# A change to a kernel

A Trainium2 kernel in raw Bass. Each change is traced through the code before it is run; then its result is given, and at the end why.

## The inputs

From the reference program:

~~~python
D_MODEL = 1024
BATCH = 1
SEQ = 256
DEPTH = 2
N_MEM = 256
D_MIX = D_MODEL
CONV_HEADS = 4
CONV_DIM = D_MIX // 4
CONV_WIDTH = 3
REC_HEADS = 4
REC_DIM = D_MIX // 2
REC_HEAD_DIM = REC_DIM // REC_HEADS
REC_EXPAND = 128
REC_FDIM = REC_HEADS * REC_EXPAND
CHUNK = 64
POOL_DIM = D_MIX - CONV_DIM - REC_DIM
POOL_WINDOWS = (2, 4, 8, 16)
POOL_GROUP = POOL_DIM // len(POOL_WINDOWS)
D_IN = 3 * CONV_DIM + 2 * REC_FDIM + 2 * REC_DIM + POOL_DIM
CA_HEADS = 4
CA_HEAD_DIM = D_MODEL // CA_HEADS
D_FF = 2816
ALPHA = (2.0 * DEPTH) ** 0.25
BETA = (8.0 * DEPTH) ** -0.25
LN_EPS = 1e-5
RMS_EPS = 1e-6
GRID_W = 64
CTX_LEN = 256
N_MIXERS = 2
N_HEADS = 8
N_KV_HEADS = 2
HEAD_DIM = D_MODEL // N_HEADS
KV_REP = N_HEADS // N_KV_HEADS
QKV_DIM = (N_HEADS + 2 * N_KV_HEADS) * HEAD_DIM
Q_BLOCK = 128
WINDOW = 128
ROPE_THETA = 10000.0
NEG_INF = -1e30
N_WINDOW_LAYERS = DEPTH // N_MIXERS
PEER_HEADS = 8
PEER_TOPK = 16
N_KEYS = 128
N_EXPERTS = N_KEYS * N_KEYS
PEER_QDIM = 256
def setup_inputs(seed=0):
    out = dict(first_inputs(seed))
    for name, value in second_inputs(seed + 1).items():
        if name != "x":
            out[name + "_2"] = value
    return out
def setup_inputs(seed=0):
    import zlib
    import numpy as np
    out = dict(_drawn_inputs(seed))
    spreads = {}
    factors = {'rec_norm_g': 8.0,
     'pool_scale': 7.025,
     'norm1_gain_2': 8.0,
     'norm2_gain_2': 4.326,
     'q_norm_gain_2': 8.0,
     'k_norm_gain_2': 8.0,
     'attn_sinks_2': 8.0}
    for name, (base, spread) in spreads.items():
        noise = np.random.default_rng([zlib.crc32(name.encode()), seed]).standard_normal(out[name].shape)
        drawn = base * np.exp(spread * noise) if base else spread * noise
        out[name] = __import__('jax').numpy.asarray(drawn.astype(out[name].dtype))
    for name, factor in factors.items():
        out[name] = (out[name] * factor).astype(out[name].dtype)
    return out
~~~

## The kernel

This version passes the check below. Parts that the changes do not touch are left out, as marked.

~~~python
from contextlib import ExitStack, contextmanager
import numpy as np
import concourse.bass as bass
from concourse import mybir
F32 = mybir.dt.float32
BF16 = mybir.dt.bfloat16
U32 = mybir.dt.uint32
U8 = mybir.dt.uint8
ALU = mybir.AluOpType
ACT = mybir.ActivationFunctionType
AX = mybir.AxisListType.X
P = 128
D = 1024
KT = D // P
T = 256
NB = T // P
# ... lines 17 to 29 left out
N_KEYS = 128
N_EXPERTS = N_KEYS * N_KEYS
PEER_H = 8
TOPK = 16
SLOTS = PEER_H * TOPK
LOWEST = -3.0e38
NEG = -1e30
WR = 4
# ... lines 38 to 43 stand in the diff
TURN_SLOTS = 2 * GR
FT_SLOTS = TURN_SLOTS // FT_STEP
HEAD_SLOTS = GR
# ... lines 47 to 49 left out
LATE_DOTS = SLOTS - FF_SLOTS - EARLY_DOTS - 8 * LEVEL_DOTS
MIX_SUMS = 8, 16, 16
assert sum(MIX_SUMS) + FF_SLOTS == SLOTS and LATE_DOTS % TURN_SLOTS == 0
CONSTS = dict(ident=128, mean_d=128, rot=128, cos=256, sin=256, rcount=512, restart=256,
              iota=16)
# ... lines 55 to 57 left out
    at, out = 0, {}
# ... lines 59 to 63 left out
class Lane:
    def __init__(self, eng, refills=()):
        self.eng, self.refills, self.loops, self.count = eng, refills, [], {}
    def begin(self, name):
        return 0 if name in self.refills else AHEAD.get(name, 0)
    def now(self, sem, back=0):
        v = self.count.setdefault(sem.name, self.begin(sem.name)) - back
        for reg, per in self.loops:
            if per.get(sem.name):
                v = reg * per[sem.name] + v
        return v
    def skip(self, sem, by):
        self.count[sem.name] = self.count.get(sem.name, self.begin(sem.name)) + by
    def next(self, sem, by=1):
        self.skip(sem, by)
        return self.now(sem)
    def adds(self, sem, by=1):
        self.skip(sem, by)
        return by
# ... lines 83 to 93 left out
def program(nc, a, out):
    with ExitStack() as ctx:
        def sems(names):
            return [ctx.enter_context(nc.semaphore(n)) for n in names.split()]
        (consts_in, window_in, vecs_in, masks_in, x_in, mem_in, ctx_in, subk_in) = sems(
            "consts_in window_in vecs_in masks_in x_in mem_in ctx_in subk_in")
        (chunk_done, gate_done, up_done, down_done) = sems(
            "chunk_done gate_done up_done down_done")
        (silu_done, hidden_done, resid_done, mean_done, centred_done, square_done, var_done, std_done,
         scaled_done, h_done) = sems(
            "silu_done hidden_done resid_done mean_done centred_done square_done var_done std_done "
            "scaled_done h_done")
        (layer_vecs, lb_max, lb_exp, eps_set, zeros_set) = sems(
            "layer_vecs lb_max lb_exp eps_set zeros_set")
        (z_done, f_done, log_done, decay_done, exp_done, qk_done, level_done, level_taken, o_done,
         o_square_done, o_ms_done, o_std_done) = sems(
            "z_done f_done log_done decay_done exp_done qk_done level_done level_taken o_done o_square_done "
            "o_ms_done o_std_done")
        (pooled_sums, pool_mm_done, pooled_done, conv_done, rec_done) = sems(
            "pooled_sums pool_mm_done pooled_done conv_done rec_done")
        (cs_done, cmax_done, cexp_done, cprob_done, cpt_done, cpt_taken, co_done, co_taken) = sems(
            "cs_done cmax_done cexp_done cprob_done cpt_done cpt_taken co_done co_taken")
        (c_silu, ada_taken, ada_done, mods_done, sq2_done, ms2_done, std2_done, norm2_done, mod2_done) = sems(
            "c_silu ada_taken ada_done mods_done sq2_done ms2_done std2_done norm2_done mod2_done")
        (qkv_taken, qk_sq_done, qk_ms_done, qk_std_done, rot_done, rot_taken, roped) = sems(
# ... lines 119 to 126 stand in the diff
            "pool_pause dve_pause dve_step stored")
        weights_in = sems(" ".join(f"weights_{s}" for s in range(WR)))
        rows_in = sems(" ".join(f"rows_{s}" for s in range(GR)))
        ff_in = [sems(f"{part}_in_0 {part}_in_1") for part in ("gate", "up", "down")]
        ff_done = [gate_done, up_done, down_done]
        def sb(name, cols, dt=F32):
            return ctx.enter_context(nc.sbuf_tensor(name, [P, cols], dt))
        def view(tile, at, *dims):
            n = int(np.prod(dims))
            names = [f"d{i}" for i in range(len(dims))]
            if len(dims) == 1:
                return tile[:, at:at + n]
            return tile[:, at:at + n].rearrange(f"p ({' '.join(names)}) -> p {' '.join(names)}",
                                                **dict(zip(names[1:], dims[1:])))
# ... lines 141 to 145 left out
        h_tm = view(sb("h_tm", NB * D), 0, NB, D)
# ... lines 147 to 161 left out
        subk = view(sb("subk", L * 2 * N_KEYS), 0, L, 2, N_KEYS)
        mods = view(sb("mods", L * 48 * 2), 0, L, 48, 2)
        gains = view(sb("gains", L * 2 * 8 * 2), 0, L, 2, 8, 2)
        idx = view(sb("idx", NB * SLOTS, U32), 0, NB, SLOTS)
        idx_now = view(sb("idx_now", 2 * GR, U32), 0, 2, GR)
        gates = view(sb("gates", NB * SLOTS), 0, NB, SLOTS)
        dots = sb("dots", SLOTS)
# ... lines 169 to 174 stand in the diff
        stats = sb("stats", 64)
        lbs = sb("lbs", 32)
        arena = sb("arena", 19044)
# ... lines 178 to 180 left out
        ident, mean_d, rot = const("ident"), const("mean_d"), const("rot")
        cos, sin, restart, iota = const("cos"), const("sin"), const("restart"), const("iota")
# ... lines 183 to 207 left out
        silu = view(arena, 17444, 2, T)
        hidden = view(arena, 17956, 2, T)
# ... lines 210 to 221 stand in the diff
        pt = view(arena, 9216, 4, REP * P)
        o_t = view(arena, 11264, HEADS, T)
        pq_t = view(arena, 4096, 16, T)
        cand = view(arena, 8192, PEER_H, TOPK * TOPK)
# ... lines 226 to 232 stand in the diff
                    arena[:, 15936:16000].bitcast(U32)]
        ada_row = view(arena, 16896, 2, 512)
        ps_a = ctx.enter_context(nc.psum_tensor("ps_a", [P, 2048], F32))
        ps_b = ctx.enter_context(nc.psum_tensor("ps_b", [P, 1024], F32))
        ps_c = ctx.enter_context(nc.psum_tensor("ps_c", [P, 512], F32))
        ps_d = ctx.enter_context(nc.psum_tensor("ps_d", [P, 512], F32))
        acc_t = view(ps_a, 0, KT, T)
        block = ctx.enter_context(nc.Block())
        @block.sync
        def _(eng):
# ... lines 243 to 251 left out
            def chunk_loads(src, at, n):
                def load(s, row):
                    eng.wait_ge(chunk_done, sp.next(chunk_done))
                    eng.dma_start(wring[:, s, :], row).then_inc(weights_in[s], sp.adds(weights_in[s], 16))
                turns = n // WR
                per = {f"weights_{s}": 16 for s in range(WR)}
                if turns > 2:
                    with sp.loop(turns, chunk_done=WR, **per) as i:
                        for s in range(WR):
                            load(s, src[bass.ds(i * WR + (at + s), 1), :, :].rearrange("a p c -> (a p) c"))
                else:
                    for j in range(n):
                        load(j % WR, src[bass.ds(at + j, 1), :, :].rearrange("a p c -> (a p) c"))
            def ff_loads(tile, ft, part):
                eng.wait_ge(ff_done[part], sp.next(ff_done[part]))
# ... lines 267 to 272 stand in the diff
                                                                    down_done=FT_STEP)
            ff_layer = {k: 16 * FT for k in ff_per} | dict(gate_done=2 * FT, up_done=2 * FT, down_done=2 * FT)
            with sp.loop(L, chunk_done=MIX_CHUNKS, **{f"weights_{s}": 16 * MIX_CHUNKS // WR for s in range(WR)},
                         **ff_layer) as l:
                for w in range(2):
# ... lines 278 to 280 left out
                    if w == 0:
                        chunk_loads(a["mix_w"], l * MIX_CHUNKS, WR)
                    else:
                        chunk_loads(a["mix_w"], l * MIX_CHUNKS + (MIX_CHUNKS - WR), WR)
                    with sp.loop(FT_TURNS, **ff_turn) as i:
                        for ft in range(FT_STEP):
                            for part in range(3):
                                ff_loads(l * (2 * FT) + (w * FT + 2 + ft) + i * FT_STEP, ft, part)
# ... lines 289 to 298 stand in the diff
        @block.gpsimd
        def _(eng):
# ... lines 301 to 304 left out
            def gather(table, where):
                per = {f"rows_{s}": 32 for s in range(GR)}
                with po.loop(SLOTS // (2 * GR), row_used=2 * GR, idx_now_done=2, **per) as i:
                    for half in range(2):
                        eng.wait_ge(row_used, po.now(row_used, -1))
                        G.tensor_copy(
                            idx_now[:, half, :], where[:, bass.ds(i * (2 * GR) + half * GR, GR)]).then_inc(idx_now_done, po.adds(idx_now_done))
                        eng.wait_ge(idx_now_done, po.now(idx_now_done))
                        for s in range(GR):
                            eng.wait_ge(row_used, po.next(row_used))
                            pause()
                            G.indirect_dma_start(
                                rows[:, s, :], None, table,
                                bass.IndirectOffsetOnAxis(ap=idx_now[:, half, s:s + 1], axis=0)).then_inc(rows_in[s], po.adds(rows_in[s], 16))
            slots = dict(row_used=2 * SLOTS, idx_now_done=4 * SLOTS // (2 * GR),
                         **{f"rows_{s}": 64 * SLOTS // (2 * GR) for s in range(GR)})
            with po.loop(L, idx_done=1, **slots) as l:
                eng.wait_ge(idx_done, po.next(idx_done))
# ... lines 323 to 326 left out
            with po.loop(L, idx_done=NB, **{k: 2 * v for k, v in slots.items()}):
                for b in range(NB):
                    eng.wait_ge(idx_done, po.next(idx_done))
# ... lines 330 to 333 left out
        def _(eng):
            pe = Lane(eng)
            mm = nc.tensor.matmul
            def chunk(s):
                eng.wait_ge(weights_in[s], pe.next(weights_in[s], 16))
                return wring[:, s, :]
            def acc_groups(src, act_ready=None):
                for j in range(KT):
# ... lines 342 to 346 left out
                    ins.then_inc(chunk_done, pe.adds(chunk_done))
            def fm_group(c, bank, src, act_ready=None):
                for t in range(2):
                    w = chunk((c + t) % WR)
                    for k in range(KT):
                        if t == 0 and act_ready:
                            act_ready(k)
                        ins = mm(bank[:, t * T:(t + 1) * T], w[:, k * P:(k + 1) * P], src[:, k, :],
                                 start=k == 0, stop=k == KT - 1)
                    ins.then_inc(chunk_done, pe.adds(chunk_done))
# ... lines 357 to 412 left out
            def attention(blocks, windowed):
# ... lines 414 to 448 left out
                pe.skip(pt_taken, 2)
# ... lines 450 to 453 left out
            def peer_scores(l):
                rms()
# ... lines 456 to 474 stand in the diff
                    ins.then_inc(sc_done, pe.adds(sc_done))
                eng.wait_ge(sc_taken, pe.next(sc_taken))
            def finish():
                eng.wait_ge(pout_done, pe.next(pout_done, NB))
                for k in range(KT):
                    for b in range(NB):
                        ins = nc.tensor.transpose(acc_t[:, k, b * P:(b + 1) * P], h_tm[:, b, k * P:(k + 1) * P], ident)
                ins.then_inc(po_tm_done, pe.adds(po_tm_done))
            eng.sem_inc(chunk_done, AHEAD["chunk_done"])
# ... lines 484 to 654 left out
        def _(eng):
            ac = Lane(eng)
            def act(out, in_, func, **k):
                return nc.scalar.activation(out, in_, func, **k)
# ... lines 659 to 671 left out
            def qkv(l, groups, first_block):
                def deviation(g):
                    eng.wait_ge(qk_ms_done, ac.next(qk_ms_done))
                    act(view(arena, 9216 + 512 * g, 512), ps_a[:, (g % 2) * 512:(g % 2 + 1) * 512], ACT.Sqrt,
                        scale=D / P, bias=eps[:, 1:2]).then_inc(qk_std_done, ac.adds(qk_std_done))
                for n, g in enumerate(groups):
                    bank = ps_b[:, (g % 2) * 512:(g % 2 + 1) * 512]
                    gain = second[:, sc_["q_gain" if g < 4 else "k_gain"][0] + l:][:, 0:1]
                    eng.wait_ge(chunk_done, ac.next(chunk_done, 2))
                    act(view(arena, 9216 + 512 * g, 512), bank, ACT.Square).then_inc(qk_sq_done, ac.adds(qk_sq_done))
                    act(view(arena, 4096 + 512 * g, 512), bank, ACT.Copy, scale=gain).then_inc(
# ... lines 683 to 685 left out
                eng.wait_ge(chunk_done, ac.next(chunk_done, 2))
                act(view(vals_tile, first_block * T, 512), ps_b[:, 512:1024], ACT.Copy).then_inc(
                    qkv_taken, ac.adds(qkv_taken))
                deviation(groups[-1])
            def attention(blocks, sink):
# ... lines 691 to 700 left out
                for u in range(units):
# ... lines 702 to 704 left out
                    for j in blocks:
                        eng.wait_ge(pt_done, ac.next(pt_done))
                        act(pt[:, j, :], (ps_c, ps_d)[j % 2][:, :], ACT.Copy).then_inc(pt_taken, ac.adds(pt_taken))
# ... lines 708 to 710 left out
                    act(o_t[:, REP * g:REP * (g + 1), b * P:(b + 1) * P],
                        ps_b[:, (u % 2) * 512:(u % 2 + 1) * 512].rearrange("p (r t) -> p r t", t=P),
                        ACT.Copy).then_inc(pv_taken, ac.adds(pv_taken))
# ... lines 714 to 732 stand in the diff
            def ada():
                with ac.loop(ADA_CHUNKS // (2 * WR), chunk_done=2 * WR, ada_taken=2):
                    for half in range(2):
                        eng.wait_ge(chunk_done, ac.next(chunk_done, WR))
                        act(ada_row[0:2, half, :], ps_b[0:2, half * 512:(half + 1) * 512], ACT.Copy).then_inc(
# ... lines 738 to 758 left out
            def feed_forward():
                def tile(ft):
                    eng.wait_ge(up_done, ac.next(up_done))
                    act(
                        silu[:, ft % 2, :], ps_b[:, (ft % 2) * 512:(ft % 2) * 512 + T], ACT.Silu).then_inc(silu_done, ac.adds(silu_done))
# ... lines 764 to 877 left out
        def _(eng):
# ... lines 879 to 881 left out
            def bcast(ap, *shape):
                return ap.to_broadcast([P, *shape])
# ... lines 884 to 928 left out
            def attention(blocks, windowed):
                n = len(blocks) * P
                for u in range(NB * GROUPS):
# ... lines 932 to 944 left out
                    V.tensor_scalar(stats[:, 4:8], stats[:, 0:4], -1.0 if windowed else -SCALE, None,
                                    ALU.mult).then_inc(s_max, ve.adds(s_max))
# ... lines 947 to 949 left out
                    if windowed:
                        V.tensor_tensor(stats[:, 8:12], stats[:, 8:12], stats[:, 16:20], ALU.add).then_inc(
# ... lines 952 to 957 left out
                    V.tensor_tensor(over_sum[u % 2], bcast(ident.unsqueeze(1), REP, P),
                                    bcast(stats[:, 20:24].unsqueeze(2), REP, P), ALU.mult).then_inc(
                        s_prob, ve.adds(s_prob))
                ve.skip(pt_done, 2 * len(blocks))
            def gated_add(x, ps, l, part, who, added, ready=None):
                for k in range(KT):
                    if ready is not None and k % 2 == 0:
                        eng.wait_ge(ready, ve.next(ready, 2))
                    V.scalar_tensor_tensor(x[:, k, :], ps[:, k, :], mods[:, l, 24 * part + 16 + k, who:who + 1],
                                           x[:, k, :], ALU.mult, ALU.add).then_inc(added, ve.adds(added))
            def best_step(step, values, left, top, at):
                if step == 2:
                    return V.match_replace(left, top[:, 0:8], values, LOWEST)
                src, best = (values, slice(0, 8)) if step < 2 else (left, slice(8, 16))
                if step in (0, 3):
# ... lines 973 to 983 stand in the diff
                                bcast(halves[:, :, 1, :].unsqueeze(2), PEER_H, TOPK, TOPK),
                                ALU.add).then_inc(dve_step, ve.adds(dve_step))
                eng.wait_ge(dve_step, ve.now(dve_step))
            ID_PARTS = 5
            def expert_ids(l, b, part):
                ids = top_i.rearrange("p (h c) a -> p h c a", c=2)
                flat = [o.rearrange("p h k a -> p (h k) a") for o in onehot]
                eng.wait_ge(dve_step, ve.now(dve_step))
                if part == 0:
                    V.tensor_copy(stats[:, 0:8], top_sc[b][:, :, 0]).then_inc(dve_step, ve.adds(dve_step))
                    V.tensor_scalar(pos_u[:, SLOTS:2 * SLOTS], pos_u[:, 0:SLOTS], 4, None,
                                    ALU.logical_shift_right).then_inc(dve_step, ve.adds(dve_step))
                    V.tensor_scalar(pos_u[:, 2 * SLOTS:], pos_u[:, 0:SLOTS], 15, None,
                                    ALU.bitwise_and).then_inc(dve_step, ve.adds(dve_step))
                    eng.wait_ge(dve_step, ve.now(dve_step))
# ... lines 999 to 1010 stand in the diff
                        V.tensor_tensor(onehot[c], onehot[c], bcast(ids[:, :, c, :].unsqueeze(2), PEER_H, TOPK, TOPK),
# ... lines 1012 to 1030 stand in the diff
                    for h in range(PEER_H):
                        best_step(step, *(v[:, h, :] for v in sum_lists[b])).then_inc(dve_step, ve.adds(dve_step))
                    eng.wait_ge(dve_step, ve.now(dve_step))
                for part in range(ID_PARTS):
                    expert_ids(l, b, part)
            def gate_experts(b):
                gate = gates[:, b, :].rearrange("p (h k) -> p h k", k=TOPK)
                eng.wait_ge(top_exp, ve.next(top_exp))
                V.tensor_reduce(stats[:, 8:16], top_sc[b], AX, ALU.add).then_inc(dve_step, ve.adds(dve_step))
# ... lines 1040 to 1042 left out
                V.tensor_tensor(gate, top_sc[b], bcast(stats[:, 16:24].unsqueeze(2), PEER_H, TOPK),
                                ALU.mult).then_inc(dve_step, ve.adds(dve_step))
# ... lines 1045 to 1081 left out
            def phase_end(summing, out, acc):
                eng.wait_ge(row_used, ve.now(row_used))
                if summing:
                    V.tensor_tensor(out, acc[0], acc[1], ALU.add).then_inc(pout_done, ve.adds(pout_done))
# ... lines 1086 to 1089 left out
            def weigh(gate):
                eng.wait_ge(gelu_done, ve.next(gelu_done))
                V.tensor_tensor(wts[:, :], wts[:, :], gate, ALU.mult).then_inc(dve_step, ve.adds(dve_step))
                eng.wait_ge(dve_step, ve.now(dve_step))
            per_turn = dict(row_used=TURN_SLOTS, dve_step=1, **{f"rows_{s}": 16 * TURN_SLOTS // GR for s in range(GR)})
            def plain_turns(summing, b, at):
                with ve.loop((SLOTS - at) // TURN_SLOTS, **per_turn) as i:
                    turn_begin(summing, i, at)
                    turn_slots(summing, h_tm[:, b, :], 0, TURN_SLOTS, acc_second)
                    turn_end(summing, i, at)
            def first_block_peer(l):
# ... lines 1101 to 1107 stand in the diff
                               for t, c in zip(list_now, (512 // n, 512 // n, TOPK, TOPK))]
                        V.tensor_copy(now[0], lists[0][:, bass.ds(i * n, n), :]).then_inc(dve_step, ve.adds(dve_step))
                        for step in range(5):
                            eng.wait_ge(dve_step, ve.now(dve_step))
                            eng.sem_inc(dve_pause, 1)
                            for q in range(n):
                                best_step(step, *(t[:, q, :] for t in now)).then_inc(dve_step, ve.adds(dve_step))
# ... lines 1115 to 1146 left out
            eng.wait_ge(dve_step, ve.now(dve_step))
            V.memset(eps[:, 1:2], RMS_EPS).then_inc(eps_set, ve.adds(eps_set))
            eng.sem_inc(row_used, AHEAD["row_used"])
# ... lines 1150 to 1155 stand in the diff
            V.tensor_tensor(lbs[:, 0:4], raw[0], lbs[:, 24:28], ALU.subtract).then_inc(dve_step, ve.adds(dve_step))
            eng.wait_ge(dve_step, ve.now(dve_step))
            V.tensor_tensor(lbs[:, 4:8], raw[1], lbs[:, 24:28], ALU.subtract).then_inc(lb_max, ve.adds(lb_max))
            eng.wait_ge(lb_exp, ve.next(lb_exp))
            V.tensor_tensor(lbs[:, 16:20], lbs[:, 8:12], lbs[:, 12:16], ALU.add).then_inc(dve_step, ve.adds(dve_step))
# ... lines 1161 to 1163 left out
            for l in range(L):
                V.tensor_tensor(
                    lbs[:, 4 * l:4 * l + 4], lbs[:, 8 + 4 * l:12 + 4 * l], lbs[:, 20:24], ALU.mult).then_inc(dve_step, ve.adds(dve_step))
            eng.wait_ge(dve_step, ve.now(dve_step))
            V.tensor_tensor(lbs[:, 8:12], lbs[:, 0:4], lbs[:, 4:8], ALU.add).then_inc(dve_step, ve.adds(dve_step))
# ... lines 1169 to 1172 left out
            for l in range(L):
                V.tensor_scalar(
                    vec(first, fc, "omlb", l * n_first, 4), raw[l], -1.0, 1.0, ALU.mult, ALU.add).then_inc(dve_step, ve.adds(dve_step))
# ... lines 1176 to 1178 left out
            ve.skip(chunk_done, QKV_CHUNKS)
            qk_norm(range(5), False, 0)
            attention([0, 1], False)
            def project_out(x, l, who):
                gated_add(x, acc_t, l, 0, who, x_added, chunk_done)
# ... lines 1184 to 1190 stand in the diff
                gate_experts(b)
            modulation(1)
            eng.wait_ge(dve_step, ve.now(dve_step))
            eng.wait_ge(idx_done, ve.now(idx_done))
# ... lines 1195 to 1202 left out
            def feed_forward(h, summing):
                at = SLOTS - FF_SLOTS if summing else 0
                def tile(ft):
# ... lines 1206 to 1208 left out
                    V.scalar_tensor_tensor(
                        hidden[:, ft % 2, :], ps_b[:, (ft % 2) * 512 + T:(ft % 2 + 1) * 512], 0.5, silu[:, ft % 2, :],
                        ALU.mult, ALU.mult).then_inc(hidden_done, ve.adds(hidden_done))
# ... lines 1212 to 1224 left out
            def layer_norm(wait=0):
                for j in range(4):
                    if wait == 2 or (wait and j == 0):
                        eng.wait_ge(chunk_done, ve.next(chunk_done, wait))
                    V.scalar_tensor_tensor(
                        resid[:, 2 * j:2 * j + 2, :], x_t[:, 2 * j:2 * j + 2, :], ALPHA, acc_t[:, 2 * j:2 * j + 2, :],
                        ALU.mult, ALU.add).then_inc(resid_done, ve.adds(resid_done))
                eng.wait_ge(mean_done, ve.next(mean_done))
                eng.wait_ge(resid_done, ve.now(resid_done))
                for j in range(4):
                    V.tensor_tensor(
                        resid[:, 2 * j:2 * j + 2, :], resid[:, 2 * j:2 * j + 2, :],
                        bcast(ps_c[:, 0:T].unsqueeze(1), 2, T), ALU.subtract).then_inc(centred_done, ve.adds(centred_done))
# ... lines 1238 to 1246 left out
            with ve.loop(L, chunk_done=MIX_CHUNKS, up_done=2 * FT, silu_done=2 * FT, down_done=2 * FT, hidden_done=2 * FT,
# ... lines 1248 to 1352 left out
                for g, dst in enumerate((pool_s[0], pool_s[1], pool_s[0], pool_s[1])):
                    t, half = g // 2, slice(64 * (g % 2), 64 * (g % 2) + 64)
# ... lines 1355 to 1367 left out
                V.tensor_tensor(dec[0], view(ps_a, 1024, REC_H, T), r, ALU.mult).then_inc(dve_step, ve.adds(dve_step))
# ... lines 1369 to 1386 left out
                for b in range(NB):
                    eng.wait_ge(cs_done, ve.next(cs_done))
                    mx, neg = stats[:, 48 + 4 * b:52 + 4 * b], stats[:, 24 + 4 * b:28 + 4 * b]
                    V.tensor_reduce(
                        mx, view(ps_a, b * 1024, CA_H, T), AX, ALU.max).then_inc(dve_step, ve.adds(dve_step))
                    eng.wait_ge(dve_step, ve.now(dve_step))
                    V.tensor_scalar(neg, mx, -CA_SCALE, None, ALU.mult).then_inc(cmax_done, ve.adds(cmax_done))
                for b in range(NB):
# ... lines 1395 to 1398 left out
                    V.tensor_tensor(
                        ca_e[b], ca_e[b], bcast(stats[:, 48 + 4 * b:52 + 4 * b].unsqueeze(2), CA_H, T), ALU.mult).then_inc(cprob_done, ve.adds(cprob_done))
# ... lines 1401 to 1406 left out
            for l in range(L):
# ... lines 1408 to 1411 left out
                ve.skip(chunk_done, QKV_CHUNKS)
                qk_norm(range(5), True, T)
                attention([0, 1, 2, 3], l == 1)
# ... lines 1415 to 1421 stand in the diff
                eng.wait_ge(po_tm_done, ve.next(po_tm_done))
                gated_add(x_t, acc_t, l, 1, 0, x_final)
                eng.wait_ge(x_final, ve.now(x_final))
DVE_STEPS = 74
def shape_constants():
# ... lines 1427 to 1435 left out
    half = P // 2
    inv = np.float32(10000.0) ** (-np.arange(0, half, 2, dtype=np.float32) / np.float32(half))
    place = np.stack([t // 64, t % 64]).astype(np.float32)
# ... lines 1439 to 1462 left out
    def act(v):
        return v.T.reshape(KT, P, T).transpose(1, 0, 2)
# ... lines 1465 to 1510 left out
~~~

## The check

Each version is built for the chip and then run in the instruction-level simulator with its race detector on. The run must end, and the outputs must be finite and agree with the reference within bounds. A version can fail by a data race, a semaphore race, a deadlock, NaN or inf, wrong values, a read of memory that it has not written, or a refusal by the build. The simulator fills memory that was never written with NaN and refuses most reads of bytes that still belong to an earlier tile.

## Change 1, to the kernel above

~~~diff
--- before.py
+++ after.py
@@ -38,6 +38,7 @@
 MIX_CHUNKS = 64
 ADA_CHUNKS, QKV_CHUNKS, WO_CHUNKS, PQ_CHUNKS = 48, 12, 8, 16
 SECOND_CHUNKS = ADA_CHUNKS + QKV_CHUNKS + WO_CHUNKS + PQ_CHUNKS
+PQ_AT = SECOND_CHUNKS - PQ_CHUNKS
 GR = 8
 FT_STEP = 4
 FT_TURNS = (FT - 2) // FT_STEP
@@ -119,8 +120,8 @@
             "qkv_taken qk_sq_done qk_ms_done qk_std_done rot_done rot_taken roped")
         (s_done, s_max, sink_exp, s_exp, s_prob, pt_done, pt_taken, pv_done, pv_taken, x_added) = sems(
             "s_done s_max sink_exp s_exp s_prob pt_done pt_taken pv_done pv_taken x_added")
-        (tm_done, tm_taken, pq_taken, sc_done, sc_taken, top_ready, top_exp, idx_done) = sems(
-            "tm_done tm_taken pq_taken sc_done sc_taken top_ready top_exp idx_done")
+        (tm_done, tm_taken, pq_taken, sc_done, sc_taken, keys_used, top_ready, top_exp, idx_done) = sems(
+            "tm_done tm_taken pq_taken sc_done sc_taken keys_used top_ready top_exp idx_done")
         (idx_now_done, row_used, dots_done, gelu_done, pout_done, po_tm_done, x_final) = sems(
             "idx_now_done row_used dots_done gelu_done pout_done po_tm_done x_final")
         (pool_pause, dve_pause, dve_step, stored) = sems(
@@ -169,6 +170,7 @@
         wts = sb("wts", SLOTS)
         stage = sb("stage", TURN_SLOTS)
         zeros = sb("zeros", 512, BF16)
+        iota_b = sb("iota_b", TOPK, BF16)
         eps = sb("eps", 2)
         cond = sb("cond", 2 * KT)
         std = sb("std", T)
@@ -210,12 +212,13 @@
         sq2 = view(arena, 0, KT, T)
         probs = [view(arena, at, REP, 2 * T) for at in (0, 13312)]
         over_sum = [view(arena, 15360 + 512 * i, REP, P) for i in range(2)]
-        pscore = [view(arena, at, 2 * PEER_H, N_KEYS) for at in (0, 10240)]
+        pscore = view(arena, 0, 2 * PEER_H, N_KEYS)
         h2 = view(arena, 2048, KT, T)
-        top_i = view(arena, 2048, 2 * PEER_H, TOPK)
-        top_sc = [view(arena, 2304 + 128 * b, PEER_H, TOPK) for b in range(NB)]
-        sel = [view(arena, 2560 + 128 * i, SLOTS) for i in range(6)]
-        pos_u = arena[:, 3328:3712].bitcast(U32)
+        top_i = arena[:, 10240:10368].bitcast(BF16).rearrange("p (j k) -> p j k", k=TOPK)
+        place = [arena[:, 10368 + 64 * c:10432 + 64 * c].bitcast(BF16) for c in range(2)]
+        top_sc = [view(arena, 10496 + 128 * b, PEER_H, TOPK) for b in range(NB)]
+        sel = [view(arena, 10752 + 128 * i, SLOTS) for i in range(4)]
+        pos_u = arena[:, 11520:11904].bitcast(U32)
         qk_raw = view(arena, 4096, 10, T)
         qk_n = view(arena, 6656, 10, T)
         qk_r = view(arena, 9216, 10, T)
@@ -226,7 +229,8 @@
         top_v = view(arena, 12288, 2 * PEER_H, TOPK)
         top_iu = arena[:, 12544:12800].bitcast(U32).rearrange("p (j k) -> p j k", k=TOPK)
         cand2 = view(arena, 12800, PEER_H, TOPK * TOPK)
-        onehot = [view(arena, at, PEER_H, TOPK, TOPK) for at in (8192, 12800)]
+        onehot = [arena[:, at:at + D].bitcast(BF16).rearrange("p (h k a) -> p h k a", k=TOPK, a=TOPK)
+                  for at in (8192, 12800)]
         pscore2 = view(arena, 14848, 2 * PEER_H, N_KEYS)
         acc_second = [view(arena, 16896 + D * i, D) for i in range(2)]
         list_now = [arena[:, 14848:15360], arena[:, 15360:15872], arena[:, 15872:15936],
@@ -267,6 +271,7 @@
                 eng.dma_start(
                     fw[:, ft % 2, part, :], a["ffn"][bass.ds(tile, 1), part, :, :].rearrange("a p c -> (a p) c")).then_inc(ff_in[part][ft % 2], sp.adds(ff_in[part][ft % 2], 16))
             chunk_loads(a["second_w"], 0, SECOND_CHUNKS)
+            chunk_loads(a["second_w"], PQ_AT, PQ_CHUNKS)
             chunk_loads(a["second_w"], SECOND_CHUNKS, ADA_CHUNKS)
             ff_per = {f"{n}_in_{s}": 16 for n in ("gate", "up", "down") for s in range(2)}
             ff_turn = {k: 16 * FT_STEP // 2 for k in ff_per} | dict(gate_done=FT_STEP, up_done=FT_STEP,
@@ -289,10 +294,12 @@
                     if w == 0:
                         chunk_loads(a["mix_w"], l * MIX_CHUNKS + WR, MIX_CHUNKS - 2 * WR)
             chunk_loads(a["second_w"], ADA_CHUNKS, SECOND_CHUNKS - ADA_CHUNKS)
+            chunk_loads(a["second_w"], PQ_AT, PQ_CHUNKS)
             chunk_loads(a["second_w"], SECOND_CHUNKS + ADA_CHUNKS + 8, 4)
             eng.wait_ge(chunk_done, sp.now(chunk_done))
             eng.dma_start(window, a["window"]).then_inc(window_in, 16)
             chunk_loads(a["second_w"], SECOND_CHUNKS + ADA_CHUNKS, SECOND_CHUNKS - ADA_CHUNKS)
+            chunk_loads(a["second_w"], SECOND_CHUNKS + PQ_AT, PQ_CHUNKS)
             eng.wait_ge(x_final, sp.next(x_final, 3 * KT))
             eng.dma_start(out, x_t).then_inc(stored, 16)
             eng.wait_ge(stored, 16)
@@ -456,19 +463,25 @@
                 for k in range(KT):
                     eng.wait_ge(mod2_done, pe.next(mod2_done))
                 for b in range(NB):
-                    for k in range(KT):
-                        ins = nc.tensor.transpose(ps_a[:, b * D + k * P:b * D + (k + 1) * P],
-                                                  h2[:, k, b * P:(b + 1) * P], ident)
-                ins.then_inc(tm_done, pe.adds(tm_done))
-                for g in range(8):
-                    if g >= 2:
-                        eng.wait_ge(pq_taken, pe.next(pq_taken))
-                    fm_group(2 * g, ps_b[:, (g % 2) * 512:(g % 2 + 1) * 512], h2)
-                eng.wait_ge(pq_taken, pe.next(pq_taken, 2))
-                eng.wait_ge(tm_taken, pe.next(tm_taken))
-                for b in range(NB):
+                    for g in range(PQ_CHUNKS // WR):
+                        if g >= 2:
+                            eng.wait_ge(pq_taken, pe.next(pq_taken))
+                        for t in range(WR):
+                            w = chunk(t)
+                            for k in range(KT):
+                                ins = mm(ps_b[:, (g % 2) * 512 + t * P:(g % 2) * 512 + (t + 1) * P],
+                                         w[:, k * P:(k + 1) * P], h2[:, k, b * P:(b + 1) * P],
+                                         start=k == 0, stop=k == KT - 1)
+                            ins.then_inc(chunk_done, pe.adds(chunk_done))
+                    eng.wait_ge(pq_taken, pe.next(pq_taken, 2))
                     if b:
                         eng.wait_ge(sc_taken, pe.next(sc_taken))
+                        for c in range(NB):
+                            for k in range(KT):
+                                ins = nc.tensor.transpose(ps_a[:, c * D + k * P:c * D + (k + 1) * P],
+                                                          h2[:, k, c * P:(c + 1) * P], ident)
+                        ins.then_inc(tm_done, pe.adds(tm_done))
+                        eng.wait_ge(tm_taken, pe.next(tm_taken))
                     for j in range(2 * PEER_H):
                         ins = mm(ps_a[:, j * N_KEYS:(j + 1) * N_KEYS], pq_t[:, j, b * P:(b + 1) * P],
                                  subk[:, l, j % 2, :], start=True, stop=True)
@@ -714,19 +727,25 @@
             def peer_scores(src, l, who):
                 ac.skip(chunk_done, WO_CHUNKS)
                 rms(src, l, 1, who, x_added)
-                eng.wait_ge(tm_done, ac.next(tm_done))
-                for j in range(4):
-                    ins = act(h_tm[:, j // 2, (j % 2) * 512:(j % 2 + 1) * 512], ps_a[:, j * 512:(j + 1) * 512], ACT.Copy)
-                ins.then_inc(tm_taken, ac.adds(tm_taken))
-                for g in range(8):
-                    eng.wait_ge(chunk_done, ac.next(chunk_done, 2))
-                    act(pq_t[:, 2 * g:2 * g + 2, :],
-                                           ps_b[:, (g % 2) * 512:(g % 2 + 1) * 512], ACT.Copy).then_inc(pq_taken, ac.adds(pq_taken))
                 for b in range(NB):
+                    for g in range(PQ_CHUNKS // WR):
+                        eng.wait_ge(chunk_done, ac.next(chunk_done, WR))
+                        act(pq_t[:, WR * g:WR * (g + 1), b * P:(b + 1) * P],
+                            ps_b[:, (g % 2) * 512:(g % 2 + 1) * 512].rearrange("p (j t) -> p j t", t=P),
+                            ACT.Copy).then_inc(pq_taken, ac.adds(pq_taken))
+                    if b:
+                        eng.wait_ge(tm_done, ac.next(tm_done))
+                        for j in range(4):
+                            ins = act(h_tm[:, j // 2, (j % 2) * 512:(j % 2 + 1) * 512],
+                                      ps_a[:, j * 512:(j + 1) * 512], ACT.Copy)
+                        ins.then_inc(tm_taken, ac.adds(tm_taken))
                     eng.wait_ge(sc_done, ac.next(sc_done))
+                    if b:
+                        eng.wait_ge(keys_used, ac.next(keys_used))
                     for j in range(4):
-                        ins = act(pscore[b][:, 4 * j:4 * j + 4, :], ps_a[:, j * 512:(j + 1) * 512], ACT.Copy)
+                        ins = act(pscore[:, 4 * j:4 * j + 4, :], ps_a[:, j * 512:(j + 1) * 512], ACT.Copy)
                     ins.then_inc(sc_taken, ac.adds(sc_taken))
+                ac.skip(keys_used, 1)
             def top_exps(b):
                 eng.wait_ge(top_ready, ac.next(top_ready))
                 act(top_sc[b], top_sc[b], ACT.Exp).then_inc(top_exp, ac.adds(top_exp))
@@ -973,11 +992,12 @@
                     return V.max(top[:, best], src)
                 return V.max_index(at[:, best], top[:, best], src)
             places = pos_u[:, 0:SLOTS].rearrange("p (h k) -> p h k", k=TOPK)
-            key_lists = [(pscore[b], pscore2, top_v, top_iu) for b in range(NB)]
+            key_lists = (pscore, pscore2, top_v, top_iu)
             sum_lists = [(cand, cand2, top_sc[b], places) for b in range(NB)]
             def sums_of_best():
                 eng.wait_ge(dve_step, ve.now(dve_step))
-                V.tensor_copy(top_i, top_iu).then_inc(dve_step, ve.adds(dve_step))
+                V.tensor_copy(top_i, top_iu).then_inc(keys_used, ve.adds(keys_used))
+                eng.wait_ge(keys_used, ve.now(keys_used))
                 halves = top_v.rearrange("p (h c) a -> p h c a", c=2)
                 V.tensor_tensor(cand.rearrange("p h (a b) -> p h a b", b=TOPK),
                                 bcast(halves[:, :, 0, :].unsqueeze(3), PEER_H, TOPK, TOPK),
@@ -999,12 +1019,12 @@
                     V.tensor_tensor(top_sc[b], top_sc[b], bcast(stats[:, 0:8].unsqueeze(2), PEER_H, TOPK),
                                     ALU.subtract).then_inc(top_ready, ve.adds(top_ready))
                     for c in range(2):
-                        V.tensor_copy(sel[c], pos_u[:, (1 + c) * SLOTS:(2 + c) * SLOTS]).then_inc(
+                        V.tensor_copy(place[c], pos_u[:, (1 + c) * SLOTS:(2 + c) * SLOTS]).then_inc(
                             dve_step, ve.adds(dve_step))
                 elif part == 1:
                     for c in range(2):
-                        V.tensor_tensor(flat[c], bcast(sel[c].unsqueeze(2), SLOTS, TOPK),
-                                        bcast(iota.unsqueeze(1), SLOTS, TOPK),
+                        V.tensor_tensor(flat[c], bcast(place[c].unsqueeze(2), SLOTS, TOPK),
+                                        bcast(iota_b[:, :].unsqueeze(1), SLOTS, TOPK),
                                         ALU.is_equal).then_inc(dve_step, ve.adds(dve_step))
                 elif part == 2:
                     for c in range(2):
@@ -1012,19 +1032,19 @@
                                         ALU.mult).then_inc(dve_step, ve.adds(dve_step))
                 elif part == 3:
                     for c in range(2):
-                        V.tensor_reduce(sel[2 + c], flat[c], AX, ALU.add).then_inc(dve_step, ve.adds(dve_step))
+                        V.tensor_reduce(sel[c], flat[c], AX, ALU.add).then_inc(dve_step, ve.adds(dve_step))
                 else:
-                    V.tensor_scalar(sel[4], sel[2], float(N_KEYS), float(l * N_EXPERTS), ALU.mult,
+                    V.tensor_scalar(sel[2], sel[0], float(N_KEYS), float(l * N_EXPERTS), ALU.mult,
                                     ALU.add).then_inc(dve_step, ve.adds(dve_step))
                     eng.wait_ge(dve_step, ve.now(dve_step))
-                    V.tensor_tensor(sel[5], sel[4], sel[3], ALU.add).then_inc(dve_step, ve.adds(dve_step))
-                    eng.wait_ge(dve_step, ve.now(dve_step))
-                    V.tensor_copy(idx[:, b, :], sel[5]).then_inc(idx_done, ve.adds(idx_done))
+                    V.tensor_tensor(sel[3], sel[2], sel[1], ALU.add).then_inc(dve_step, ve.adds(dve_step))
+                    eng.wait_ge(dve_step, ve.now(dve_step))
+                    V.tensor_copy(idx[:, b, :], sel[3]).then_inc(idx_done, ve.adds(idx_done))
             def top_experts(l, b):
                 eng.wait_ge(sc_taken, ve.next(sc_taken))
                 for step in range(5):
                     for j in range(2 * PEER_H):
-                        best_step(step, *(v[:, j, :] for v in key_lists[b])).then_inc(dve_step, ve.adds(dve_step))
+                        best_step(step, *(v[:, j, :] for v in key_lists)).then_inc(dve_step, ve.adds(dve_step))
                     eng.wait_ge(dve_step, ve.now(dve_step))
                 sums_of_best()
                 for step in range(5):
@@ -1101,7 +1121,7 @@
                 h, half = h_tm[:, 0, :], SLOTS // 2
                 turns = half // TURN_SLOTS
                 eng.wait_ge(sc_taken, ve.next(sc_taken))
-                for at, n, lists in ((0, 2 * PEER_H // turns, key_lists[1]), (half, PEER_H // turns, sum_lists[1])):
+                for at, n, lists in ((0, 2 * PEER_H // turns, key_lists), (half, PEER_H // turns, sum_lists[1])):
                     with ve.loop(turns, **per_turn | dict(dve_step=4 + 5 * n)) as i:
                         turn_begin(False, i, at)
                         now = [t[:, 0:n * c].rearrange("p (j k) -> p j k", j=n)
@@ -1150,6 +1170,7 @@
             eng.sem_inc(hidden_done, AHEAD["hidden_done"])
             eng.wait_ge(vecs_in, 32)
             eng.wait_ge(consts_in, 16)
+            V.tensor_copy(iota_b[:, :], iota).then_inc(dve_step, ve.adds(dve_step))
             raw = [vec(first, fc, "lb", l * n_first, 4) for l in range(L)]
             V.tensor_tensor(lbs[:, 24:28], raw[0], raw[1], ALU.max).then_inc(dve_step, ve.adds(dve_step))
             eng.wait_ge(dve_step, ve.now(dve_step))
@@ -1184,7 +1205,7 @@
             project_out(ctx_t, 0, 1)
             eng.wait_ge(x_added, ve.now(x_added))
             rms(ctx_t)
-            ve.skip(chunk_done, PQ_CHUNKS)
+            ve.skip(chunk_done, NB * PQ_CHUNKS)
             for b in range(NB):
                 top_experts(0, b)
             for b in range(NB):
@@ -1415,7 +1436,7 @@
                 project_out(x_t, l, 0)
                 eng.wait_ge(x_added, ve.now(x_added))
                 rms(x_t)
-                ve.skip(chunk_done, PQ_CHUNKS)
+                ve.skip(chunk_done, NB * PQ_CHUNKS)
                 top_experts(l, 0)
                 first_block_peer(l)
                 second_block_peer(l)
~~~

### Trace

1. Inventory of the diff.
 - `PQ_AT` = 84 - 16 = 68; new semaphore `keys_used`; new tile `iota_b` (16 bf16).
 - Arena: one `pscore` at 0:2048; `top_i`, `place`, `top_sc`, `sel`, `pos_u` between 10240 and 11904; `onehot` becomes bf16.
 - SP: three extra loads of 16 query chunks.
 - PE: projection per block into ps_b, scores and transposes into ps_a.
 - ACT: the mirrored evacuations, with a `keys_used` wait.
 - DVE: `key_lists` is single, `top_i` copy increments `keys_used`, ids use bf16, `iota_b` is filled, chunk skip is `NB * PQ_CHUNKS`.

2. Chunk counts. Does each query pass see the right weights? SP first loads 84 chunks, the last sixteen being 68..83, then 68..83 again, then layer 1's 48. PE takes 4 groups of 4 per block: 16 for b=0 and 16 for b=1, total 32. Sixteen is four ring turns, so slot `t` is right for `chunk(t)`: counts before it are 48+12+8=68, a multiple of 4. In the final stage, 36 chunks end with PQ, then 16 more at 68, then the four at 84+48+8. For layer 1, 36 from 132 end at 167, then 84+68=152..167 again. ACT consumes 4x4 per block, 32 in all; DVE skips 32. All lanes agree.

3. Column mapping. Group g, t writes ps_b columns `(g%2)*512 + t*128`, and ACT copies them as [P,4,128] into `pq_t[:, 4g:4g+4, b*P:(b+1)*P]`. For g=0 chunks 0..3, for g=3 chunks 12..15. Chunk j lands in row j, 512 elements on each side.

4. ps_b reuse. Four groups share one bank, each with `start=k == 0`. Does a later start lose an earlier sum? The Trainium skill's PSUM page says that the first flag clears bits and not data; each group is finished before the next starts, so the data stays. PE waits `pq_taken` once at g=2, once at g=3, then two more: 4 per block, against 4 ACT increments. Before g=2 writes bank 0, g=0's copy has completed. Before b=1, g=0, all four copies have.

5. ps_a reuse. Scores for b=0 fill 16x128 = 2048 columns. At b=1 PE waits `sc_taken` (value 1 of this call) before the transposes, so ACT's reads of all four banks are behind it. `tm_done` comes once; ACT copies `h_tm` and increments `tm_taken`; PE waits for that before b=1's scores. The wait after the loop takes the second `sc_taken`. Per call: sc_done 2, sc_taken 2, tm_done 1, tm_taken 1. Initially ps_a held `acc_t`; `gated_add` reads it before `x_added`, which DVE waits for ahead of the rms chain that ends in mod2_done. The old content is therefore finished with.

6. Late `h_tm`. Does DVE read it before ACT writes it? `first_block_peer` opens with `eng.wait_ge(sc_taken, ve.next(sc_taken))`, the second one, whose increment follows the h_tm copies in ACT's strict queue, and PE's tm_taken wait also precedes the scores it needs. The context path waits for the second sc_taken in `top_experts(0, 1)`. Closed.

7. h2 now lives through b=1's projection and transposes, while DVE runs `top_experts(·,0)`. Does DVE overwrite 2048:4096? Its writes are pscore2 14848:16896, top_v 12288:12544, top_iu 12544:12800, cand 8192:10240, cand2 12800:14848, top_i 10240:10368, place 10368:10496, top_sc 10496:10752, sel 10752:11264, pos_u 11520:11904, and onehot 8192:9216 and 12800:13824. None touches h2, nor pq_t 4096:8192, which ACT writes and PE reads at that time. The old top_i at 2048 would have collided, and it has moved.

8. Shared `pscore`. ACT writes block 1's scores after `keys_used`. DVE's key steps read pscore in steps 0..2, each step ends in a wait on `dve_step`, and only afterwards does the `top_i` copy increment `keys_used`. So every read has completed. Values: first call DVE reaches 1 in b=0's sums_of_best, ACT waits 1; DVE reaches 2 for b=1, ACT skips 1. Next call ACT waits 3, with DVE at 2 from before. For the other calls the second increment lies in the lines of `first_block_peer` that are left out; the printed list structure requires top_i for block 1, so the function is used there by all signs. No early release is possible: value 3 comes only from the next block 0.

9. Cycle check. ACT b=1 waits keys_used, DVE needs only the first sc_taken, which ACT has already given. PE's next needs are sc_taken and tm_taken, both from ACT with no DVE wait before tm_taken. No circle.

10. dve_step accounting. `sums_of_best` now makes one dve_step instead of two. The turn loops declare 4 + 5n from their own body, and sums_of_best is not in the printed body. The copy itself is awaited by `ve.now(keys_used)`, and cand by the following dve_step wait. The added `iota_b` step sits outside any loop.

11. bf16 exactness. Places are 0..15, key ids 0..127, one-hot values 0 or 1; bf16's 8 significant bits hold all of them. `tensor_reduce` writes fp32 sel[0], sel[1], so no low-precision output accumulates. sel[2] = 128*sel[0] + l*16384 and sel[3], at most 32767, stay fp32. Shapes: 1024 words give 2048 bf16 = 8x16x16; top_i 128 words give 256; place 64 words give 128. All are VectorE operands in SBUF.

12. First writer of the new names. `place[c]` is copied after the wait on the shifts and read in part 1 behind the opening wait. `iota_b` is written after `consts_in`; the next waits on dve_step cover it long before part 1. Growth is 32 bytes.

13. Relocated lists against attention's tiles. qk_r 9216:11776, pt and o_t 11264:13312 share the new range. Their reads by PE end with the output projection, whose chunk increments precede `x_added` and thus the search. The next writers, ACT's qkv, wait on chunks, whose PE inputs depend on later DVE work in its program order; the norm lines are left out. The mixer's arena tenants likewise lie in lines left out, behind DVE's idx_done wait.

14. No fault stands in the printed lines. The riskiest access is ACT's overwrite of the single pscore for block 1, closed by `eng.wait_ge(keys_used, ac.next(keys_used))`. The remaining doubt is an unseen arena tenant or an unseen step count; the forecast is that the version passes.

Verdict before the run: it passes the check (chance of passing: 83 in 100).

### Result

The version passed the check.

## Why change 1 passed

A near version failed with a data race:

~~~text
RaceCondition: Single-core race (core 0)
WRITE(arena) without proper synchronization with prior op READ(arena) which is PE instruction #614, but this WRITE is only synchronized with PE instructions through #525.
Prior Instruction I-2689 :  PE Matmult wait:S[weights_3]>=384 out=[dt.float32@ps_b_set+384:[[1024, 128], [1, 128]]] in=[dt.float32@arena_set+2176:[[19044, 128], [1, 128]], dt.float32@wring_set+3072:[[4096, 128], [1, 128]]] start_tensor_calc=True stop_tensor_calc=False tile_size=(128, 128) tile_position=(0, 0) 
[cut]
~~~

From that version to this one (the hunks that bear on the fault; 4 others are left out):

~~~diff
--- before.py
+++ after.py
@@ -121,6 +121,6 @@
         (s_done, s_max, sink_exp, s_exp, s_prob, pt_done, pt_taken, pv_done, pv_taken, x_added) = sems(
             "s_done s_max sink_exp s_exp s_prob pt_done pt_taken pv_done pv_taken x_added")
-        (tm_done, tm_taken, pq_taken, sc_done, sc_taken, top_ready, top_exp, idx_done) = sems(
-            "tm_done tm_taken pq_taken sc_done sc_taken top_ready top_exp idx_done")
+        (tm_done, tm_taken, pq_taken, sc_done, sc_taken, keys_used, top_ready, top_exp, idx_done) = sems(
+            "tm_done tm_taken pq_taken sc_done sc_taken keys_used top_ready top_exp idx_done")
         (idx_now_done, row_used, dots_done, gelu_done, pout_done, po_tm_done, x_final) = sems(
             "idx_now_done row_used dots_done gelu_done pout_done po_tm_done x_final")
@@ -212,10 +213,11 @@
         probs = [view(arena, at, REP, 2 * T) for at in (0, 13312)]
         over_sum = [view(arena, 15360 + 512 * i, REP, P) for i in range(2)]
-        pscore = [view(arena, at, 2 * PEER_H, N_KEYS) for at in (0, 10240)]
+        pscore = view(arena, 0, 2 * PEER_H, N_KEYS)
         h2 = view(arena, 2048, KT, T)
-        top_i = view(arena, 2048, 2 * PEER_H, TOPK)
-        top_sc = [view(arena, 2304 + 128 * b, PEER_H, TOPK) for b in range(NB)]
-        sel = [view(arena, 2560 + 128 * i, SLOTS) for i in range(6)]
-        pos_u = arena[:, 3328:3712].bitcast(U32)
+        top_i = arena[:, 10240:10368].bitcast(BF16).rearrange("p (j k) -> p j k", k=TOPK)
+        place = [arena[:, 10368 + 64 * c:10432 + 64 * c].bitcast(BF16) for c in range(2)]
+        top_sc = [view(arena, 10496 + 128 * b, PEER_H, TOPK) for b in range(NB)]
+        sel = [view(arena, 10752 + 128 * i, SLOTS) for i in range(4)]
+        pos_u = arena[:, 11520:11904].bitcast(U32)
         qk_raw = view(arena, 4096, 10, T)
         qk_n = view(arena, 6656, 10, T)
@@ -738,7 +741,10 @@
                         ins.then_inc(tm_taken, ac.adds(tm_taken))
                     eng.wait_ge(sc_done, ac.next(sc_done))
+                    if b:
+                        eng.wait_ge(keys_used, ac.next(keys_used))
                     for j in range(4):
-                        ins = act(pscore[b][:, 4 * j:4 * j + 4, :], ps_a[:, j * 512:(j + 1) * 512], ACT.Copy)
+                        ins = act(pscore[:, 4 * j:4 * j + 4, :], ps_a[:, j * 512:(j + 1) * 512], ACT.Copy)
                     ins.then_inc(sc_taken, ac.adds(sc_taken))
+                ac.skip(keys_used, 1)
             def top_exps(b):
                 eng.wait_ge(top_ready, ac.next(top_ready))
@@ -987,9 +993,10 @@
                 return V.max_index(at[:, best], top[:, best], src)
             places = pos_u[:, 0:SLOTS].rearrange("p (h k) -> p h k", k=TOPK)
-            key_lists = [(pscore[b], pscore2, top_v, top_iu) for b in range(NB)]
+            key_lists = (pscore, pscore2, top_v, top_iu)
             sum_lists = [(cand, cand2, top_sc[b], places) for b in range(NB)]
             def sums_of_best():
                 eng.wait_ge(dve_step, ve.now(dve_step))
-                V.tensor_copy(top_i, top_iu).then_inc(dve_step, ve.adds(dve_step))
+                V.tensor_copy(top_i, top_iu).then_inc(keys_used, ve.adds(keys_used))
+                eng.wait_ge(keys_used, ve.now(keys_used))
                 halves = top_v.rearrange("p (h c) a -> p h c a", c=2)
                 V.tensor_tensor(cand.rearrange("p h (a b) -> p h a b", b=TOPK),
@@ -1026,17 +1033,17 @@
                 elif part == 3:
                     for c in range(2):
-                        V.tensor_reduce(sel[2 + c], flat[c], AX, ALU.add).then_inc(dve_step, ve.adds(dve_step))
+                        V.tensor_reduce(sel[c], flat[c], AX, ALU.add).then_inc(dve_step, ve.adds(dve_step))
                 else:
-                    V.tensor_scalar(sel[4], sel[2], float(N_KEYS), float(l * N_EXPERTS), ALU.mult,
+                    V.tensor_scalar(sel[2], sel[0], float(N_KEYS), float(l * N_EXPERTS), ALU.mult,
                                     ALU.add).then_inc(dve_step, ve.adds(dve_step))
                     eng.wait_ge(dve_step, ve.now(dve_step))
-                    V.tensor_tensor(sel[5], sel[4], sel[3], ALU.add).then_inc(dve_step, ve.adds(dve_step))
-                    eng.wait_ge(dve_step, ve.now(dve_step))
-                    V.tensor_copy(idx[:, b, :], sel[5]).then_inc(idx_done, ve.adds(idx_done))
+                    V.tensor_tensor(sel[3], sel[2], sel[1], ALU.add).then_inc(dve_step, ve.adds(dve_step))
+                    eng.wait_ge(dve_step, ve.now(dve_step))
+                    V.tensor_copy(idx[:, b, :], sel[3]).then_inc(idx_done, ve.adds(idx_done))
             def top_experts(l, b):
                 eng.wait_ge(sc_taken, ve.next(sc_taken))
                 for step in range(5):
                     for j in range(2 * PEER_H):
-                        best_step(step, *(v[:, j, :] for v in key_lists[b])).then_inc(dve_step, ve.adds(dve_step))
+                        best_step(step, *(v[:, j, :] for v in key_lists)).then_inc(dve_step, ve.adds(dve_step))
                     eng.wait_ge(dve_step, ve.now(dve_step))
                 sums_of_best()
@@ -1115,5 +1122,5 @@
                 turns = half // TURN_SLOTS
                 eng.wait_ge(sc_taken, ve.next(sc_taken))
-                for at, n, lists in ((0, 2 * PEER_H // turns, key_lists[1]), (half, PEER_H // turns, sum_lists[1])):
+                for at, n, lists in ((0, 2 * PEER_H // turns, key_lists), (half, PEER_H // turns, sum_lists[1])):
                     with ve.loop(turns, **per_turn | dict(dve_step=4 + 5 * n)) as i:
                         turn_begin(False, i, at)
~~~

The change projects queries block by block, so PE still reads `h2` for block 1 while DVE runs the block 0 search. `h2` is `view(arena, 2048, KT, T)`, words 2048 to 4096. The layout must keep the search lists out of it.

The near version had `top_i = view(arena, 2048, ...)`, with `top_sc`, `sel` and `pos_u` up to 3712. Its message names a PE read of arena from 2176, 128 columns: `h2` for k = 0, block 1. The wait `weights_3>=384` is the 24th fill of slot 3: 17 from the first 68 chunks, 4 from block 0, then the third of block 1. The output at ps_b 384 agrees with g = 2, t = 3. The writer is cut off in the message. Of the search lists printed, only `top_i`, at 2048 to 2304, overlaps the words read, 2176 to 2304, so the write is `V.tensor_copy(top_i, top_iu)`. DVE had waited only for block 0's `sc_taken`, which does not cover this later matmul.

In the passing version `top_i` starts at 10240 and `pos_u` ends at 11904. That range lay under the old second `pscore`, so one `pscore` at 0 remains. ACT may refill it only after `eng.wait_ge(keys_used, ac.next(keys_used))`; the copy that increments it follows the waits on every key search.

The rule, from the message: a write needs synchronization with another engine's earlier read of the same bytes. In SBUF, disjoint bytes remove the need.

On a chip. No chip run of this version is shown, and a pass in the simulator leaves that open.

The trace in hindsight. The forecast was right. Step 7 decided it: it listed every arena write of DVE's search against 2048:4096 and said that the old `top_i` would have collided, which the near run bears out. Step 8 closed the other half, the refill of the single `pscore`. Step 14 ranked that refill as riskiest; the run shown concerns `h2`, and dropping the `keys_used` wait was not run. One range in step 13 is loosely given: 11264:13312 is `o_t` alone, while `pt` is `view(arena, 9216, 4, REP * P)`, words 9216:11264, which also overlaps the new lists; the argument there is unchanged. Step 8's "used there by all signs" is a guess about lines left out of `first_block_peer`; steps 10 and 13 also rest partly on lines left out. The pass settles for the simulator the doubts over arena tenants and step counts that step 14 left open.

To carry over. When a change splits a producer loop by block so that a consumer of block 0 overlaps block 1's work, list every scratch range the consumer writes against every buffer the later block still reads. If clearing that overlap merges two buffers into one, check the wait before its refill.
